# One transformer block: differential attention, multiscale pooling, gated merge and MLP

A Trainium2 kernel in Tile, and a series of changes to it. Each change is traced through the code, then its result is given.

The kernel keeps most activations transposed, with features on partitions and 512 tokens along the free dimension, and runs each weight product as three float32r matmuls per 128-row block on rounded and remainder halves of both operands. A first phase loads the input, computes the values and the norm statistics; then a loop over 8 heads runs `qk` and `attn` while a list of filler calls computes the pooling and gate projections and `merge` joins the branches. Output projection, MLP and final norm follow, with a second temporary pool `tp2` opened after `tp` is closed. SBUF pools `cp`, `big`, `wp` and `tp` hold constants, 16 KiB activation slots, weights and temporaries, and the eight PSUM banks are tags `b0` to `b7`. Tile adds the semaphores that the recorded reads and writes of each tile need, and a tag's slot passes on only after all accessors of the tile that held it.

## The reference

~~~python
import math
import jax, jax.numpy as jnp
from jax import lax
import numpy as np
D_MODEL = 1024
BATCH = 1
SEQ = 512
DEPTH = 1
N_HEADS = 8
HEAD_DIM = D_MODEL // (2 * N_HEADS)
V_DIM = 2 * HEAD_DIM
ATT_QK_WIDTH = N_HEADS * 2 * HEAD_DIM
ATT_V_WIDTH = N_HEADS * V_DIM
ROPE_DIM = HEAD_DIM // 4
ROPE_THETA = 500000.0
Q_BLOCK = 128
POOL_WINDOWS = (2, 4, 8, 16)
N_POOL_GROUPS = 4
POOL_GROUP_IN = 128
POOL_WIDTH = N_POOL_GROUPS * POOL_GROUP_IN
POOL_GROUP_OUT = D_MODEL // N_POOL_GROUPS
N_BRANCHES = 2
D_FF = 4 * D_MODEL
IN_WIDTH = 2 * ATT_QK_WIDTH + ATT_V_WIDTH + POOL_WIDTH + N_BRANCHES * D_MODEL
RMS_EPS = 1e-6
kernel_name = "hybrid_diffattn_pool_gated_block"
def lambda_init(layer_idx):
    return 0.8 - 0.6 * math.exp(-0.3 * layer_idx)
def rmsnorm(x, g):
    xf = x.astype(jnp.float32)
    y = xf * lax.rsqrt(jnp.mean(xf * xf, axis=-1, keepdims=True) + RMS_EPS)
    return (y * g.astype(jnp.float32)).astype(x.dtype)
def rope_partial(t, cos, sin):
    half = ROPE_DIM // 2
    t1 = t[..., :half]
    t2 = t[..., half:ROPE_DIM]
    rest = t[..., ROPE_DIM:]
    return jnp.concatenate([t1 * cos - t2 * sin, t2 * cos + t1 * sin, rest], axis=-1)
def diff_attention(q, k, v, positions, lam, subln_g, lam_init):
    B, S = q.shape[0], q.shape[1]
    inv_freq = ROPE_THETA ** (-jnp.arange(0, ROPE_DIM, 2, dtype=jnp.float32) / ROPE_DIM)
    ang = positions.astype(jnp.float32)[..., None] * inv_freq
    cos = jnp.cos(ang)[:, :, None, :].astype(q.dtype)
    sin = jnp.sin(ang)[:, :, None, :].astype(q.dtype)
    q = rope_partial(q.reshape(B, S, N_HEADS * 2, HEAD_DIM), cos, sin).reshape(B, S, N_HEADS, 2, HEAD_DIM)
    k = rope_partial(k.reshape(B, S, N_HEADS * 2, HEAD_DIM), cos, sin).reshape(B, S, N_HEADS, 2, HEAD_DIM)
    q = q * (HEAD_DIM ** -0.5)
    outs = []
    for i in range(S // Q_BLOCK):
        q0 = i * Q_BLOCK
        kend = q0 + Q_BLOCK
        qb = q[:, q0:kend]
        kb = k[:, :kend]
        vb = v[:, :kend]
        s = jnp.einsum('bqhcd,bkhcd->bhcqk', qb, kb).astype(jnp.float32)
        mask = jnp.arange(kend)[None, :] <= (q0 + jnp.arange(Q_BLOCK))[:, None]
        s = jnp.where(mask, s, -jnp.inf)
        p = jax.nn.softmax(s, axis=-1)
        w = p[:, :, 0] - lam * p[:, :, 1]
        outs.append(jnp.einsum('bhqk,bkhd->bqhd', w.astype(v.dtype), vb))
    o = jnp.concatenate(outs, axis=1)
    o = rmsnorm(o, subln_g) * (1.0 - lam_init)
    return o.reshape(B, S, ATT_V_WIDTH)
def multiscale_pool(u, w_pool, pool_scale):
    B, S = u.shape[0], u.shape[1]
    uf = u.astype(jnp.float32).reshape(B, S, N_POOL_GROUPS, POOL_GROUP_IN)
    c = lax.cumsum(uf, axis=1)
    idx = jnp.arange(S)
    parts = []
    for g, w in enumerate(POOL_WINDOWS):
        cg = c[:, :, g]
        c_prev = jnp.pad(cg, ((0, 0), (w, 0), (0, 0)))[:, :S]
        cnt = jnp.minimum(idx + 1, w).astype(jnp.float32)[None, :, None]
        parts.append((cg - c_prev) / cnt - uf[:, :, g])
    d = jnp.stack(parts, axis=2).astype(u.dtype)
    y = jnp.einsum('bsgc,gcd->bsgd', d, w_pool).reshape(B, S, D_MODEL)
    return y * pool_scale
def setup_inputs(seed: int = 0) -> dict:
    key = jax.random.key(seed)
    ks = jax.random.split(key, 18)
    f32 = jnp.float32
    x = jax.random.normal(ks[0], (BATCH, SEQ, D_MODEL), f32)
    offs = jax.random.randint(ks[1], (BATCH, 1), 0, 1024, dtype=jnp.int32)
    positions = (offs + jnp.arange(SEQ, dtype=jnp.int32)[None, :]).astype(jnp.int32)
    gain = lambda k, n: 1.0 + 0.02 * jax.random.normal(k, (DEPTH, n), f32)
    return {
        "x": x,
        "positions": positions,
        "norm_attn_g": gain(ks[2], D_MODEL),
        "w_in": jax.random.normal(ks[3], (DEPTH, D_MODEL, IN_WIDTH), f32) * D_MODEL ** -0.5,
        "lam_q1": 0.1 * jax.random.normal(ks[4], (DEPTH, HEAD_DIM), f32),
        "lam_k1": 0.1 * jax.random.normal(ks[5], (DEPTH, HEAD_DIM), f32),
        "lam_q2": 0.1 * jax.random.normal(ks[6], (DEPTH, HEAD_DIM), f32),
        "lam_k2": 0.1 * jax.random.normal(ks[7], (DEPTH, HEAD_DIM), f32),
        "subln_g": gain(ks[8], V_DIM),
        "w_pool": jax.random.normal(ks[9], (DEPTH, N_POOL_GROUPS, POOL_GROUP_IN, POOL_GROUP_OUT), f32) * POOL_GROUP_IN ** -0.5,
        "pool_scale": 1.0 + 0.1 * jax.random.normal(ks[10], (DEPTH, D_MODEL), f32),
        "w_out": jax.random.normal(ks[11], (DEPTH, D_MODEL, D_MODEL), f32) * D_MODEL ** -0.5,
        "norm_mlp_g": gain(ks[12], D_MODEL),
        "w_up": jax.random.normal(ks[13], (DEPTH, D_MODEL, D_FF), f32) * D_MODEL ** -0.5,
        "w_down": jax.random.normal(ks[14], (DEPTH, D_FF, D_MODEL), f32) * D_FF ** -0.5,
        "final_norm_g": 1.0 + 0.02 * jax.random.normal(ks[15], (D_MODEL,), f32),
    }
def reference(x, positions, norm_attn_g, w_in, lam_q1, lam_k1, lam_q2, lam_k2, subln_g,
              w_pool, pool_scale, w_out, norm_mlp_g, w_up, w_down, final_norm_g):
    B, S = x.shape[0], x.shape[1]
    splits = np.cumsum([ATT_QK_WIDTH, ATT_QK_WIDTH, ATT_V_WIDTH, POOL_WIDTH]).tolist()
    for l in range(DEPTH):
        lam_init = lambda_init(l)
        h = rmsnorm(x, norm_attn_g[l])
        u = h @ w_in[l]
        u_q, u_k, u_v, u_pool, u_gate = jnp.split(u, splits, axis=-1)
        q = u_q.reshape(B, S, N_HEADS, 2, HEAD_DIM)
        k = u_k.reshape(B, S, N_HEADS, 2, HEAD_DIM)
        v = u_v.reshape(B, S, N_HEADS, V_DIM)
        lam = (jnp.exp(jnp.sum(lam_q1[l].astype(jnp.float32) * lam_k1[l].astype(jnp.float32)))
               - jnp.exp(jnp.sum(lam_q2[l].astype(jnp.float32) * lam_k2[l].astype(jnp.float32)))
               + lam_init)
        a = diff_attention(q, k, v, positions, lam, subln_g[l], lam_init)
        p = multiscale_pool(u_pool, w_pool[l], pool_scale[l])
        gates = jax.nn.sigmoid(u_gate.reshape(B, S, N_BRANCHES, D_MODEL))
        merged = gates[:, :, 0] * a + gates[:, :, 1] * p
        x = x + (merged @ w_out[l]).astype(x.dtype)
        h2 = rmsnorm(x, norm_mlp_g[l])
        z = jnp.square(jax.nn.relu(h2 @ w_up[l]))
        x = x + (z @ w_down[l]).astype(x.dtype)
    return rmsnorm(x, final_norm_g)
_drawn_inputs = setup_inputs
def setup_inputs(seed=0):
    import zlib
    import numpy as np
    out = dict(_drawn_inputs(seed))
    spreads = {}
    factors = {'norm_attn_g': 3.165,
     'lam_k1': 4.54,
     'lam_q2': 4.817,
     'subln_g': 18.518,
     'norm_mlp_g': 10.309,
     'final_norm_g': 22.911,
     'pool_scale': 2.833}
    for name, (base, spread) in spreads.items():
        noise = np.random.default_rng([zlib.crc32(name.encode()), seed]).standard_normal(out[name].shape)
        drawn = base * np.exp(spread * noise) if base else spread * noise
        out[name] = __import__('jax').numpy.asarray(drawn.astype(out[name].dtype))
    for name, factor in factors.items():
        out[name] = (out[name] * factor).astype(out[name].dtype)
    return out
~~~

## The kernel

This version passes the check below.

~~~python
import math
from contextlib import ExitStack
import numpy as np
import concourse.bass as bass
import concourse.tile as tile
from concourse import mybir
from concourse._compat import with_exitstack
from concourse.masks import make_identity
F32 = mybir.dt.float32
F32R = mybir.dt.float32r
I32 = mybir.dt.int32
AF = mybir.ActivationFunctionType
ALU = mybir.AluOpType
AX = mybir.AxisListType
P = 128
S = 512
D = 1024
NK = D // P
H = 8
NT = S // P
EPS = 1e-6
NCON = 313
LAM_INIT = 0.8 - 0.6 * math.exp(-0.3 * 0)
WINDOWS = (2, 4, 8, 16)
NEG = -3.0e38
MAGIC = 1.5 * 2.0**23
INV_FREQ = (1.0, 0.1939227432012558, 0.03760603070259094, 0.007292664609849453, 0.0014142135623842478,
            0.00027424818836152554, 5.3182957344688475e-05, 1.0313385246263351e-05)
def _pieces(v, n, bits=11):
    out = []
    for _ in range(n):
        e = math.floor(math.log2(abs(v)))
        q = 2.0 ** (e - bits + 1)
        p = math.floor(v / q) * q
        out.append(p)
        v -= p
    out.append(float(np.float32(v)))
    return out
SWAP = list(range(8, 16)) + list(range(0, 8)) + list(range(16, 32))
LAG = (2, 5, 7, 10, 12, 14, 15, 20)
@with_exitstack
def block_kernel(ctx, tc, xT, pos, consts, w_in, w_v, w_pool, w_out, w_up, w_dn, out):
    nc = tc.nc
    V, A, G, T = nc.vector, nc.scalar, nc.gpsimd, nc.tensor
    EXPLN = "natural_log_exp_and_others"
    A.preload_act_table_set(EXPLN)
    def after(later, earlier):
        tc.add_manual_dep(
            later.ins, earlier.ins.name,
            mybir.DependencyInfo(mybir.DependencyClass.NoSync, mybir.DependencyReason.DATA), reason="issue order",
        )
    ctx1 = ExitStack()
    cp = ctx.enter_context(tc.tile_pool(name="cp", bufs=1))
    big = ctx.enter_context(tc.tile_pool(name="big", bufs=1))
    wp = ctx.enter_context(tc.tile_pool(name="wp", bufs=1))
    tp = ctx1.enter_context(tc.tile_pool(name="tp", bufs=1))
    ps = ctx.enter_context(tc.tile_pool(name="ps", bufs=1, space=bass.MemoryType.PSUM))
    def bank(i, name):
        return ps.tile([P, S], F32, tag=f"b{i}", name=name)
    class Rot:
        def __init__(self, ids):
            self.ids, self.n = ids, 0
        def __call__(self, name):
            b = bank(self.ids[self.n % len(self.ids)], name)
            self.n += 1
            return b
    def B16(slot, dt, name):
        return big.tile([P, NK, S], dt, tag=f"s{slot}", name=name)
    def tmp(tag, name, shape=(P, S), dt=F32, bufs=2):
        return tp.tile(list(shape), dt, tag=tag, name=name, bufs=bufs)
    def f(ap):
        return ap.bitcast(F32)
    def load_w(src, name, nsplit=1, parts=None):
        raw = wp.tile([P, 1024], F32, tag="wr", name=f"wr_{name}", bufs=3)
        if nsplit == 1:
            nc.sync.dma_start(out=raw, in_=src)
        else:
            w = 1024 // nsplit
            for i in range(nsplit)[parts or slice(None)]:
                nc.sync.dma_start(out=raw[:, i * w : (i + 1) * w], in_=src[:, i * w : (i + 1) * w])
        hi = wp.tile([P, 1024], F32R, tag="wh", name=f"wh_{name}", bufs=4)
        lo = wp.tile([P, 1024], F32R, tag="wl", name=f"wl_{name}", bufs=4)
        return raw, hi, lo
    def split_w(raw, hi, lo, sl=slice(0, 1024), eng=None):
        ins = A.copy(out=hi[:, sl], in_=raw[:, sl])
        (eng or G).tensor_tensor(out=lo[:, sl], in0=raw[:, sl], in1=f(hi)[:, sl], op=ALU.subtract)
        return ins
    def get_w(src, name, eng=None):
        raw, hi, lo = load_w(src, name)
        split_w(raw, hi, lo, eng=eng)
        return hi, lo
    def mm3(acc, hi, lo, rh, rl):
        for k in range(NK):
            c = slice(k * P, (k + 1) * P)
            T.matmul(acc, lhsT=hi[:, c], rhs=rh[:, k, :], start=k == 0, stop=False)
            T.matmul(acc, lhsT=hi[:, c], rhs=rl[:, k, :], start=False, stop=False)
        for k in range(NK):
            c = slice(k * P, (k + 1) * P)
            T.matmul(acc, lhsT=lo[:, c], rhs=rh[:, k, :], start=False, stop=k == NK - 1)
    con = cp.tile([P, NCON], F32, name="con")
    g1c, g2c, gfc, pscc = (con[:, 8 * i : 8 * i + 8] for i in range(4))
    wv0 = load_w(w_v[0, 0], "v0_0", 2, slice(0, 1))
    nc.sync.dma_start(out=g1c, in_=consts[:, 0:8])
    invc = con[:, 32:40]
    rcc = con[:, 40:56]
    lamv = con[:, 56:312].rearrange("p (a d) -> p a d", a=4)
    subc = con[:, 312:313]
    posi = cp.tile([P, NT], I32, name="posi")
    xh = B16(0, F32R, "xh")
    xl = B16(1, F32R, "xl")
    ident = cp.tile([P, P], F32, name="ident")
    make_identity(nc, ident)
    onesr = cp.tile([P, P], F32R, name="onesr")
    ones = f(onesr)
    G.memset(ones, 1.0)
    eps = cp.tile([P, 1], F32, name="eps")
    G.memset(eps, EPS)
    mask = cp.tile([P, S], F32, name="mask")
    G.memset(mask, 0.0)
    G.affine_select(
        out=mask[:, 384:512], in_=mask[:, 384:512], pattern=[[-1, P]],
        compare_op=ALU.is_ge, fill=NEG, base=0, channel_multiplier=1,
    )
    warm = bank(7, "warm")
    for _ in range(8):
        T.matmul(warm[:, :P], lhsT=ones, rhs=ones, start=True, stop=True)
    ssx = tmp("y", "ssx", bufs=1)
    vh = B16(2, F32R, "vh")
    vl = B16(3, F32R, "vl")
    rcol = cp.tile([P, NT, 2], F32, name="rcol")
    rb = cp.tile([P, S], F32, name="rb")
    gt0 = tmp("g", "gx0", (P, 4, S), bufs=1)
    def xprep(k):
        xt = gt0[:, k % 4, :]
        nc.sync.dma_start(out=xt, in_=xT[k])
        A.activation(out=xh[:, k, :], in_=xt, func=AF.Copy, scale=g1c[:, k : k + 1])
        V.scalar_tensor_tensor(
            out=xl[:, k, :], in0=xt, scalar=g1c[:, k : k + 1], in1=f(xh)[:, k, :],
            op0=ALU.mult, op1=ALU.subtract,
        )
    def xsquare(k):
        xt = gt0[:, k % 4, :]
        if k == 0:
            ins = A.activation(out=ssx, in_=xt, func=AF.Square)
        else:
            sq = tmp("sq", f"sq{k}")
            ins = A.activation(out=sq, in_=xt, func=AF.Square)
            G.tensor_tensor(out=ssx, in0=ssx, in1=sq, op=ALU.add)
        return ins
    def rsqrt(dst, src, t, n):
        A.activation(out=dst, in_=src, func=AF.Ln, scale=1.0 / n, bias=eps)
        A.activation(out=dst, in_=dst, func=AF.Exp, scale=-0.5)
        A.activation(out=t, in_=dst, func=AF.Square, scale=1.0 / math.sqrt(n))
        V.scalar_tensor_tensor(out=t, in0=src, scalar=n * EPS, in1=t, op0=ALU.add, op1=ALU.mult)
        V.scalar_tensor_tensor(out=dst, in0=t, scalar=-3.0, in1=dst, op0=ALU.add, op1=ALU.mult)
    for n in range(2):
        accs = [bank(4 * n + t, f"v{n}_{t}") for t in range(NT)]
        for kk in range(4):
            if n == 0:
                xprep(2 * kk)
            if n == 0 and kk == 0:
                raw, hi, lo = wv0
                nc.sync.dma_start(out=raw[:, 512:], in_=w_v[0, 0, :, 512:])
            else:
                raw, hi, lo = load_w(w_v[n, kk], f"v{n}_{kk}", 2 if n == 0 else 1)
            for k2 in range(2):
                if n == 0 and k2 == 1:
                    xprep(2 * kk + 1)
                sl = slice(k2 * 512, k2 * 512 + 512)
                split = split_w(raw, hi, lo, sl, eng=V)
                k = 2 * kk + k2
                for t in range(NT):
                    tsl = slice(t * P, t * P + P)
                    T.matmul(accs[t], lhsT=xh[:, k, tsl], rhs=hi[:, sl], start=k == 0, stop=False)
                    T.matmul(accs[t], lhsT=xh[:, k, tsl], rhs=lo[:, sl], start=False, stop=False)
                    T.matmul(accs[t], lhsT=xl[:, k, tsl], rhs=hi[:, sl], start=False, stop=k == NK - 1)
                if n == 0:
                    after(xsquare(k), split)
        if n == 0:
            pr = bank(4, "pr")
            T.matmul(pr, lhsT=ones, rhs=ssx, start=True, stop=True)
            rsqrt(rb, pr, tmp("sq", "nt1"), D)
            A.mul(out=rb, in_=rb, mul=-0.5)
            pc = bank(5, "pc")
            for t in range(NT):
                T.matmul(pc[:, 2 * t : 2 * t + 2], lhsT=ssx[:, t * P : t * P + P], rhs=ones[:, 0:2], start=True, stop=True)
            rct = cp.tile([P, NT, 2], F32, name="rct")
            rsqrt(rcol, pc[:, 0:8].rearrange("p (a b) -> p a b", a=NT), rct, D)
            A.mul(out=rcol, in_=rcol, mul=-0.5)
        for t in range(NT):
            vd = [v_[:, 4 * n : 4 * n + 4, t * P : t * P + P] for v_ in (vh, f(vh), vl)]
            av = accs[t].rearrange("p (h d) -> p h d", h=4)
            A.activation(out=vd[0], in_=av, func=AF.Copy, scale=rcol[:, t, 0:1])
            V.scalar_tensor_tensor(
                out=vd[2], in0=av, scalar=rcol[:, t, 0:1], in1=vd[1],
                op0=ALU.mult, op1=ALU.subtract,
            )
    nc.sync.dma_start(out=con[:, 8:], in_=consts[:, 8:])
    nc.sync.dma_start(out=posi, in_=pos)
    lpr = tmp("pb", "lpr", (P, 2, 64), bufs=1)
    V.tensor_tensor(out=lpr, in0=lamv[:, 0:2, :], in1=lamv[:, 2:4, :], op=ALU.mult)
    lsum = cp.tile([P, 2], F32, name="lsum")
    V.reduce_sum(out=lsum, in_=lpr, axis=AX.X)
    A.activation(out=lsum, in_=lsum, func=AF.Exp)
    lvec = cp.tile([P, 2], F32, name="lvec")
    G.memset(lvec[:, 0:1], 1.0)
    V.tensor_tensor(out=lvec[:, 1:2], in0=lsum[:, 1:2], in1=lsum[:, 0:1], op=ALU.subtract)
    V.tensor_scalar(out=lvec[:, 1:2], in0=lvec[:, 1:2], scalar1=-LAM_INIT, scalar2=None, op0=ALU.add)
    V.tensor_scalar(out=subc, in0=subc, scalar1=-0.5 * (1.0 - LAM_INIT), scalar2=None, op0=ALU.mult)
    sh = [P, NT, 8]
    posf = cp.tile([P, NT], F32, name="posf")
    V.tensor_copy(out=posf, in_=posi)
    r_ = cp.tile(sh, F32, name="r_")
    k_ = cp.tile(sh, F32, name="k_")
    kh_ = cp.tile(sh, F32, name="kh_")
    V.tensor_tensor(
        out=r_, in0=posf.rearrange("p (t o) -> p t o", o=1).to_broadcast(sh),
        in1=invc.rearrange("p (o f) -> p o f", o=1).to_broadcast(sh), op=ALU.mult,
    )
    def rnd(dst, src, scale):
        V.tensor_scalar(out=dst, in0=src, scalar1=scale, scalar2=MAGIC, op0=ALU.mult, op1=ALU.add)
        V.tensor_scalar(out=dst, in0=dst, scalar1=-MAGIC, scalar2=None, op0=ALU.add)
    def submul(kk, c):
        V.scalar_tensor_tensor(out=r_, in0=kk, scalar=-c, in1=r_, op0=ALU.mult, op1=ALU.add)
    TP = 2.0 * math.pi
    rnd(k_, r_, 1.0 / (TP * 4096))
    rnd(kh_, k_, 1.0 / 512)
    V.tensor_scalar(out=kh_, in0=kh_, scalar1=512.0, scalar2=None, op0=ALU.mult)
    V.tensor_tensor(out=k_, in0=k_, in1=kh_, op=ALU.subtract)
    for c in _pieces(TP * 4096, 3):
        submul(kh_, c)
        submul(k_, c)
    rnd(k_, r_, 1.0 / TP)
    for c in _pieces(TP, 2):
        submul(k_, c)
    arg = cp.tile([P, 2, NT, 8], F32, name="arg")
    V.tensor_scalar(out=k_, in0=r_, scalar1=-1.0, scalar2=math.pi, op0=ALU.mult, op1=ALU.add)
    V.tensor_tensor(out=kh_, in0=r_, in1=k_, op=ALU.min)
    V.tensor_scalar(out=k_, in0=r_, scalar1=-1.0, scalar2=-math.pi, op0=ALU.mult, op1=ALU.add)
    V.tensor_tensor(out=arg[:, 1], in0=kh_, in1=k_, op=ALU.max)
    V.tensor_scalar(out=k_, in0=r_, scalar1=-1.0, scalar2=None, op0=ALU.mult)
    V.tensor_tensor(out=k_, in0=k_, in1=r_, op=ALU.max)
    V.tensor_scalar(out=arg[:, 0], in0=k_, scalar1=-1.0, scalar2=math.pi / 2, op0=ALU.mult, op1=ALU.add)
    sn = A.activation(out=arg, in_=arg, func=AF.Sin)
    after(A.preload_act_table_set(EXPLN), sn)
    tabs = []
    for i, fill in ((0, 1.0), (1, 0.0)):
        tk = tmp("q1", f"rt{i}", (P, NT, 2, 8, 8))
        G.memset(tk, fill)
        for c in range(2):
            for x_ in range(2):
                sc = -1.0 if (i == 1 and x_ == 0) else 1.0
                V.tensor_scalar(out=tk[:, :, c, x_, :], in0=arg[:, i], scalar1=sc, scalar2=None, op0=ALU.mult)
        pt = bank((0, 1)[i], f"pt{i}")
        for t in range(NT):
            T.transpose(out=pt[:, t * P : t * P + P], in_=tk[:, t].rearrange("p c x f -> p (c x f)"), identity=ident)
        tab = cp.tile([P, S], F32, name=f"tab{i}")
        V.tensor_tensor(out=tab, in0=pt, in1=rb, op=ALU.mult)
        tabs.append(tab)
    cosR, sinR = tabs
    acc = Rot((0, 1, 2))
    sbk = Rot((3, 4))
    tbk = Rot((5, 6))
    obk = Rot((7,))
    mh, ml = vh, vl
    wt_all = big.tile([P, 2, NT, S], F32R, tag="s4", name="wt")
    def rope(acc_, name):
        q1 = tmp("q1", f"q1{name}")
        V.tensor_tensor(out=q1, in0=acc_, in1=cosR, op=ALU.mult)
        sw = tmp("sw", f"sw{name}")
        V.stream_shuffle(out=sw, in_=acc_, mask=SWAP)
        G.tensor_tensor(out=sw, in0=sw, in1=sinR, op=ALU.mult)
        V.tensor_tensor(out=q1, in0=q1, in1=sw, op=ALU.add)
        return q1
    def proj(m, name, eng=None):
        hi, lo = get_w(w_in[m], name, eng)
        a_ = acc(name)
        mm3(a_, hi, lo, xh, xl)
        return a_
    lo_, hi_ = slice(0, 64), slice(64, 128)
    kzs = [cp.tile([P, 2, S], F32R, name=f"kz{i}") for i in range(2)]
    for kz in kzs:
        G.memset(f(kz)[hi_, 0, :], 0.0)
        G.memset(f(kz)[lo_, 1, :], 0.0)
    def qk(h):
        qs = tp.tile([P, 2, S], F32R, tag="qs", name=f"qs{h}", bufs=2)
        ks = tp.tile([P, 2, S], F32R, tag="ks", name=f"ks{h}", bufs=2)
        kz = kzs[h % 2]
        q = rope(proj(h, f"q{h}", V), f"q{h}")
        for c, own, oth in ((0, lo_, hi_), (1, hi_, lo_)):
            A.copy(out=qs[own, c, :], in_=q[own])
            V.tensor_tensor(out=qs[oth, c, :], in0=q[own], in1=f(qs)[own, c, :], op=ALU.subtract)
        k = rope(proj(8 + h, f"k{h}", V), f"k{h}")
        for c, own, oth in ((0, lo_, hi_), (1, hi_, lo_)):
            A.copy(out=kz[own, c, :], in_=k[own])
        for c, own, oth in ((0, lo_, hi_), (1, hi_, lo_)):
            A.copy(out=ks[oth, c, :], in_=f(kz)[own, c, :])
            G.tensor_tensor(out=ks[own, c, :], in0=k[own], in1=f(kz)[own, c, :], op=ALU.subtract)
        return qs, ks, kz
    def attn(h, qs, ks, kz):
        wt = wt_all
        for i in range(NT):
            N = (i + 1) * P
            qsl = slice(i * P, i * P + P)
            pr = tmp(f"p{i}", f"p{h}_{i}", (P, 2, N), bufs=1)
            st = tmp("st", f"st{h}_{i}", (P, 6), bufs=3)
            for c in range(2):
                s_ = sbk(f"s{h}_{i}_{c}")
                T.matmul(s_[:, :N], lhsT=qs[:, c, qsl], rhs=ks[:, c, :N], start=True, stop=False)
                T.matmul(s_[:, :N], lhsT=qs[:, c, qsl], rhs=kz[:, c, :N], start=False, stop=True)
                V.tensor_tensor_reduce(
                    out=pr[:, c, :N], in0=s_[:, :N], in1=mask[:, S - N :], scale=-0.125, scalar=-NEG,
                    op0=ALU.add, op1=ALU.min, accum_out=st[:, c : c + 1],
                )
                A.activation(out=pr[:, c, :N], in_=pr[:, c, :N], func=AF.Exp, scale=-1.0,
                             bias=st[:, c : c + 1], accum_out=st[:, 2 + c : 3 + c])
            V.reciprocal(out=st[:, 4:6], in_=st[:, 2:4])
            V.tensor_tensor(out=st[:, 4:6], in0=st[:, 4:6], in1=lvec, op=ALU.mult)
            A.activation(out=pr[:, 1, :N], in_=pr[:, 1, :N], func=AF.Copy, scale=st[:, 5:6])
            V.scalar_tensor_tensor(out=pr[:, 0, :N], in0=pr[:, 0, :N], scalar=st[:, 4:5], in1=pr[:, 1, :N],
                                   op0=ALU.mult, op1=ALU.add)
            t_ = tbk(f"t{h}_{i}")
            for j in range(i + 1):
                T.transpose(out=t_[:, j * P : j * P + P], in_=pr[:, 0, j * P : j * P + P], identity=ident)
            tv = t_[:, :N].rearrange("p (j q) -> p j q", q=P)
            A.copy(out=wt[:, 0, : i + 1, qsl], in_=tv)
            V.tensor_tensor(out=wt[:, 1, : i + 1, qsl], in0=tv, in1=f(wt)[:, 0, : i + 1, qsl], op=ALU.subtract)
        o_ = obk(f"o{h}")
        n = 0
        for vv, ww in ((vh, 0), (vl, 0), (vh, 1)):
            for j in range(NT):
                T.matmul(o_[:, j * P :], lhsT=vv[:, h, j * P : j * P + P], rhs=wt[:, ww, j, j * P :], start=n == 0, stop=n == 11,
                         skip_group_check=True)
                n += 1
        o = tmp("o", f"o{h}", bufs=2)
        A.copy(out=o, in_=o_)
        sqh = tmp("sqh", f"sqh{h}", dt=F32R, bufs=1)
        A.activation(out=sqh, in_=o_, func=AF.Square)
        sql = tmp("y", f"sql{h}", dt=F32R, bufs=1)
        sq = tmp("sq", f"sqo{h}")
        (V if h == H - 1 else G).tensor_tensor(out=sq, in0=o, in1=o, op=ALU.mult)
        (V if h == H - 1 else G).tensor_tensor(out=sql, in0=sq, in1=f(sqh), op=ALU.subtract)
        ss = obk(f"ss{h}")
        T.matmul(ss, lhsT=onesr, rhs=sqh, start=True, stop=False)
        T.matmul(ss, lhsT=onesr, rhs=sql, start=False, stop=True)
        y = tmp("y", f"y{h}", bufs=1)
        rsqrt(y, ss, sq, P)
        if h == H - 1:
            return o, y
        V.scalar_tensor_tensor(out=o, in0=o, scalar=subc, in1=y, op0=ALU.mult, op1=ALU.mult)
        return o, None
    def pool(g):
        w = WINDOWS[g]
        a_ = proj(24 + g, f"u{g}")
        pad = tmp("u", f"u{g}", (P, 16 + S), bufs=1)
        G.memset(pad[:, :16], 0.0)
        u = pad[:, 16:]
        V.tensor_tensor(out=u, in0=a_, in1=rb, op=ALU.mult)
        bufs_ = [tmp("pa", f"pa{g}", (P, 16 + S), bufs=1), tmp("pb", f"pb{g}", (P, 16 + S), bufs=1)]
        for b_ in bufs_[:g]:
            G.memset(b_[:, :16], 0.0)
        cur, s_ = pad, 1
        n = 0
        while s_ < w:
            nxt = bufs_[n % 2]
            G.tensor_tensor(out=nxt[:, 16:], in0=cur[:, 16:], in1=cur[:, 16 - s_ : 16 + S - s_], op=ALU.add)
            cur, s_, n = nxt, 2 * s_, n + 1
        win = cur[:, 16:]
        d = bufs_[n % 2][:, 16:]
        V.scalar_tensor_tensor(out=d, in0=win, scalar=1.0 / w, in1=u, op0=ALU.mult, op1=ALU.subtract)
        V.tensor_tensor(out=d[:, :w], in0=win[:, :w], in1=rcc[:, :w], op=ALU.mult)
        V.tensor_tensor(out=d[:, :w], in0=d[:, :w], in1=u[:, :w], op=ALU.subtract)
        dh = tmp("dh", f"dh{g}", dt=F32R, bufs=1)
        dl = tmp("dl", f"dl{g}", dt=F32R, bufs=1)
        A.copy(out=dh, in_=d)
        V.tensor_tensor(out=dl, in0=d, in1=f(dh), op=ALU.subtract)
        wr = tmp("sq", f"wpr{g}", (P, 256))
        nc.sync.dma_start(out=wr, in_=w_pool[:, g, :])
        wph = wt_all[:, 0, 2, 0:256]
        wpl = wt_all[:, 1, 2, 0:256]
        A.copy(out=wph, in_=wr)
        V.tensor_tensor(out=wpl, in0=wr, in1=f(wph), op=ALU.subtract)
        return dh, dl, wph, wpl
    def gate(m, name, dst):
        a_ = proj(m, name, V)
        V.tensor_tensor(out=dst, in0=a_, in1=rb, op=ALU.mult)
    def merge(h, a, sa, sp, dh, dl, wph, wpl):
        a, y = a
        if y is not None:
            V.scalar_tensor_tensor(out=a, in0=a, scalar=subc, in1=sa, op0=ALU.mult, op1=ALU.mult)
            V.tensor_tensor(out=a, in0=a, in1=y, op=ALU.mult)
        else:
            G.tensor_tensor(out=a, in0=a, in1=sa, op=ALU.mult)
        p_ = acc(f"pp{h}")
        c = slice((h % 2) * P, (h % 2) * P + P)
        T.matmul(p_, lhsT=wph[:, c], rhs=dh, start=True, stop=False)
        T.matmul(p_, lhsT=wph[:, c], rhs=dl, start=False, stop=False)
        T.matmul(p_, lhsT=wpl[:, c], rhs=dh, start=False, stop=True)
        V.scalar_tensor_tensor(out=sp, in0=p_, scalar=pscc[:, h : h + 1], in1=sp, op0=ALU.mult, op1=ALU.mult)
        V.tensor_tensor(out=a, in0=a, in1=sp, op=ALU.add)
        A.copy(out=mh[:, h, :], in_=a)
        V.tensor_tensor(out=ml[:, h, :], in0=a, in1=f(mh)[:, h, :], op=ALU.subtract)
    state = {}
    def filler_list():
        for g in range(4):
            def p_(g=g):
                state["gt", g] = tmp("g", f"g{g}", (P, 4, S), bufs=1)
                state["p", g] = pool(g)
            yield p_
            for i in range(4):
                h = 2 * g + i // 2
                def g_(g=g, i=i, h=h):
                    gate((28, 36)[i % 2] + h, ("ga", "gp")[i % 2] + str(h), state["gt", g][:, i])
                    if i == 3:
                        gt = state["gt", g]
                        sg = A.activation(out=gt, in_=gt, func=AF.Sigmoid)
                        after(A.preload_act_table_set(EXPLN), sg)
                yield g_
    fillers = list(filler_list())
    nf = 0
    outs = {}
    cur = qk(0)
    for h in range(H):
        outs[h] = attn(h, *cur)
        cur = qk(h + 1) if h < H - 1 else None
        while nf < LAG[h]:
            fillers[nf]()
            nf += 1
            if nf % 5 == 0:
                g = nf // 5 - 1
                gt = state["gt", g]
                for i in range(2):
                    merge(2 * g + i, outs[2 * g + i], gt[:, 2 * i], gt[:, 2 * i + 1], *state["p", g])
    ctx1.close()
    tp = ctx.enter_context(tc.tile_pool(name="tp2", bufs=1))
    x1 = B16(0, F32, "x1")
    gh = B16(1, F32R, "x1gh")
    gl = tp.tile([P, NK, S], F32R, name="x1gl")
    acc = Rot(tuple(range(8)))
    ssx2 = tmp("ssx", "ssx2", bufs=1)
    for m in range(NK):
        xt = tmp("xr", f"xres{m}", bufs=4)
        nc.sync.dma_start(out=xt, in_=xT[m])
        hi, lo = get_w(w_out[m], f"o{m}")
        a_ = acc(f"po{m}")
        mm3(a_, hi, lo, mh, ml)
        V.tensor_tensor(out=x1[:, m, :], in0=a_, in1=xt, op=ALU.add)
        A.activation(out=gh[:, m, :], in_=x1[:, m, :], func=AF.Copy, scale=g2c[:, m : m + 1])
        V.scalar_tensor_tensor(out=gl[:, m, :], in0=x1[:, m, :], scalar=g2c[:, m : m + 1], in1=f(gh)[:, m, :],
                               op0=ALU.mult, op1=ALU.subtract)
        if m == 0:
            A.activation(out=ssx2, in_=x1[:, m, :], func=AF.Square)
        else:
            sq = tmp("sq", f"sq2_{m}")
            A.activation(out=sq, in_=x1[:, m, :], func=AF.Square)
            G.tensor_tensor(out=ssx2, in0=ssx2, in1=sq, op=ALU.add)
    rb2 = tmp("rb2", "rb2", bufs=1)
    def norm2():
        pr2 = acc("pr2")
        T.matmul(pr2, lhsT=ones, rhs=ssx2, start=True, stop=True)
        rsqrt(rb2, pr2, tmp("sq", "nt2"), D)
        A.mul(out=rb2, in_=rb2, mul=-0.5)
    zpad = tp.tile([P, NK, S], F32R, name="zp")
    zslots = [(2, 3), (4, None), (2, 3), (4, None)]
    zt = []
    def up(q):
        zh = B16(zslots[q][0], F32R, f"zh{q}")
        zl = B16(zslots[q][1], F32R, f"zl{q}") if zslots[q][1] else zpad
        zt.append((zh, zl))
        for m in range(8):
            hi, lo = get_w(w_up[q * 8 + m], f"up{q}_{m}")
            a_ = acc(f"pu{q}_{m}")
            mm3(a_, hi, lo, gh, gl)
            if q == 0 and m == 0:
                norm2()
            y = tmp("q1", f"y{q}_{m}")
            V.tensor_tensor(out=y, in0=a_, in1=rb2, op=ALU.mult)
            V.scalar_tensor_tensor(out=y, in0=y, scalar=0.0, in1=y, op0=ALU.max, op1=ALU.mult)
            A.copy(out=zh[:, m, :], in_=y)
            V.tensor_tensor(out=zl[:, m, :], in0=y, in1=f(zh)[:, m, :], op=ALU.subtract)
    def down(q):
        zh, zl = zt[q]
        for m in range(NK):
            hi, lo = get_w(w_dn[m, q], f"dn{q}_{m}")
            a_ = acc(f"pd{q}_{m}")
            mm3(a_, hi, lo, zh, zl)
            V.tensor_tensor(out=x1[:, m, :], in0=a_, in1=x1[:, m, :], op=ALU.add)
    up(0)
    up(1)
    down(0)
    up(2)
    down(1)
    up(3)
    down(2)
    V.tensor_scalar(out=gfc, in0=gfc, scalar1=-0.5, scalar2=None, op0=ALU.mult)
    zh, zl = zt[3]
    NF = 4
    HS = S // 2
    ssx3 = tmp("ssx", "ssx3", bufs=1)
    def finish(m, a_, t0, t1):
        xs = x1[:, m, t0:t1]
        V.tensor_tensor(out=xs, in0=a_, in1=xs, op=ALU.add)
        sq = tmp("sq", f"sq3_{m}_{t0}")[:, : t1 - t0]
        if m == NK - 1:
            A.activation(out=sq, in_=xs, func=AF.Square)
            return sq
        if m == 0:
            A.activation(out=ssx3[:, t0:t1], in_=xs, func=AF.Square)
        else:
            A.activation(out=sq, in_=xs, func=AF.Square)
            G.tensor_tensor(out=ssx3[:, t0:t1], in0=ssx3[:, t0:t1], in1=sq, op=ALU.add)
        A.activation(out=xs, in_=xs, func=AF.Copy, scale=gfc[:, m : m + 1])
    ws = []
    for m in range(NK):
        hi, lo = get_w(w_dn[m, 3], f"dn3_{m}")
        if m < NF:
            a_ = acc(f"pd3_{m}")
            mm3(a_, hi, lo, zh, zl)
            finish(m, a_, 0, S)
        else:
            ws.append((m, hi, lo))
    rbf = tmp("y", "rbf", bufs=1)
    for t0 in (0, HS):
        t1 = t0 + HS
        for m, hi, lo in ws:
            a_ = acc(f"pd3_{m}_{t0}")[:, :HS]
            mm3(a_, hi, lo, zh[:, :, t0:t1], zl[:, :, t0:t1])
            sq = finish(m, a_, t0, t1)
        pf = acc(f"pf{t0}")[:, :HS]
        T.matmul(pf, lhsT=ones, rhs=ssx3[:, t0:t1], start=True, stop=False)
        T.matmul(pf, lhsT=ones, rhs=sq, start=False, stop=True)
        rsqrt(rbf[:, t0:t1], pf, tmp("sq", f"nt{t0}")[:, :HS], D)
        yo = tmp("yo", f"yo{t0}", (P, NK, HS), bufs=1)
        for m in (0, 1, 2, 3, 4, 6, 5, 7):
            if m == NK - 1:
                V.scalar_tensor_tensor(out=yo[:, m], in0=x1[:, m, t0:t1], scalar=gfc[:, m : m + 1],
                                       in1=rbf[:, t0:t1], op0=ALU.mult, op1=ALU.mult)
            else:
                (G if m in (2, 5) else V).tensor_tensor(
                    out=yo[:, m], in0=x1[:, m, t0:t1], in1=rbf[:, t0:t1], op=ALU.mult)
        for m0, m1 in ((0, 1), (1, 3), (3, 6), (6, 8)):
            nc.sync.dma_start(out=out[m0:m1, :, t0:t1].rearrange("m p t -> p m t"), in_=yo[:, m0:m1])
def kernel(x, positions, norm_attn_g, w_in, lam_q1, lam_k1, lam_q2, lam_k2, subln_g,
           w_pool, pool_scale, w_out, norm_mlp_g, w_up, w_down, final_norm_g):
    import concourse.bacc as bacc
    from concourse.bass_utils import run_bass_kernel_spmd
    a = np.asarray
    c = np.ascontiguousarray
    def col(v):
        return c(a(v).reshape(-1, P).T)
    def mtiles(w):
        k, m = w.shape
        return c(w.reshape(k // P, P, m // P, P).transpose(2, 1, 0, 3).reshape(m // P, P, k))
    w_in0 = a(w_in)[0]
    inv = np.array(INV_FREQ, np.float32)
    lam4 = np.stack([a(lam_q1)[0], a(lam_q2)[0], a(lam_k1)[0], a(lam_k2)[0]])
    wd = a(w_down)[0].reshape(4, 8, P, 8, P).transpose(3, 0, 2, 1, 4).reshape(8, 4, P, 1024)
    con = np.concatenate(
        [col(a(v).reshape(-1)) for v in (norm_attn_g, norm_mlp_g, final_norm_g, pool_scale)]
        + [np.broadcast_to(v.astype(np.float32), (P, v.size)) for v in (
            inv, np.float32(1) / np.arange(1, 17, dtype=np.float32), lam4.reshape(-1))]
        + [col(a(subln_g)[0])], axis=1)
    arrays = {
        "xT": c(a(x)[0].T.reshape(NK, P, S)),
        "pos": c(a(positions)[0].reshape(NT, P).T),
        "consts": c(con),
        "w_in": mtiles(w_in0),
        "w_v": c(w_in0[:, 2048:3072].reshape(4, 2, P, 2, 512).transpose(3, 0, 2, 1, 4).reshape(2, 4, P, 1024)),
        "w_pool": c(a(w_pool)[0].transpose(1, 0, 2)),
        "w_out": mtiles(a(w_out)[0]),
        "w_up": mtiles(a(w_up)[0]),
        "w_dn": c(wd),
    }
    nc = bacc.Bacc("TRN2", target_bir_lowering=False, num_devices=1)
    args = [
        nc.dram_tensor(n, v.shape, mybir.dt.from_np(v.dtype), kind="ExternalInput").ap()
        for n, v in arrays.items()
    ]
    args.append(nc.dram_tensor("out", (NK, P, S), F32, kind="ExternalOutput").ap())
    with tile.TileContext(nc, schedule_with_timeline_sim=True) as tc:
        block_kernel(tc, *args)
    r = run_bass_kernel_spmd(nc, [arrays], core_ids=[0])
    o = r.results[0]["out"].reshape(D, S)
    return c(o.T)[None]
~~~

## The check

Each version is built for the chip and then run in the instruction-level simulator with its race detector on. The run must end, and the outputs must be finite and agree with the reference within bounds. A version can fail by a data race (a PSUM bank conflict among them), a semaphore race, a deadlock, NaN or inf, wrong values, a read of memory that it has not written, or a refusal by the build. The simulator fills memory that was never written with NaN and refuses most reads of bytes that still belong to an earlier tile. Tile gives a tile its slot at its first write; tiles of one tag take their slots in the order in which the code first writes them, while other ready work may be reordered; a deadlock over slots is found when the kernel is built.

## Change 1, to the kernel above

~~~diff
--- before.py
+++ after.py
@@ -110,9 +110,10 @@
     xl = B16(1, F32R, "xl")
     ident = cp.tile([P, P], F32, name="ident")
     make_identity(nc, ident)
+    ones = cp.tile([P, P], F32, name="ones")
+    G.memset(ones, 1.0)
     onesr = cp.tile([P, P], F32R, name="onesr")
-    ones = f(onesr)
-    G.memset(ones, 1.0)
+    G.memset(f(onesr), 1.0)
     eps = cp.tile([P, 1], F32, name="eps")
     G.memset(eps, EPS)
     mask = cp.tile([P, S], F32, name="mask")
@@ -278,36 +279,31 @@
         mm3(a_, hi, lo, xh, xl)
         return a_
     lo_, hi_ = slice(0, 64), slice(64, 128)
-    kzs = [cp.tile([P, 2, S], F32R, name=f"kz{i}") for i in range(2)]
-    for kz in kzs:
-        G.memset(f(kz)[hi_, 0, :], 0.0)
-        G.memset(f(kz)[lo_, 1, :], 0.0)
     def qk(h):
         qs = tp.tile([P, 2, S], F32R, tag="qs", name=f"qs{h}", bufs=2)
         ks = tp.tile([P, 2, S], F32R, tag="ks", name=f"ks{h}", bufs=2)
-        kz = kzs[h % 2]
+        kf = tp.tile([P, S], F32R, tag="kf", name=f"kf{h}", bufs=2)
         q = rope(proj(h, f"q{h}", V), f"q{h}")
         for c, own, oth in ((0, lo_, hi_), (1, hi_, lo_)):
             A.copy(out=qs[own, c, :], in_=q[own])
             V.tensor_tensor(out=qs[oth, c, :], in0=q[own], in1=f(qs)[own, c, :], op=ALU.subtract)
         k = rope(proj(8 + h, f"k{h}", V), f"k{h}")
+        A.copy(out=kf, in_=k)
         for c, own, oth in ((0, lo_, hi_), (1, hi_, lo_)):
-            A.copy(out=kz[own, c, :], in_=k[own])
-        for c, own, oth in ((0, lo_, hi_), (1, hi_, lo_)):
-            A.copy(out=ks[oth, c, :], in_=f(kz)[own, c, :])
-            G.tensor_tensor(out=ks[own, c, :], in0=k[own], in1=f(kz)[own, c, :], op=ALU.subtract)
-        return qs, ks, kz
-    def attn(h, qs, ks, kz):
+            A.copy(out=ks[oth, c, :], in_=f(kf)[own])
+            G.tensor_tensor(out=ks[own, c, :], in0=k[own], in1=f(kf)[own], op=ALU.subtract)
+        return qs, ks, kf
+    def attn(h, qs, ks, kf):
         wt = wt_all
         for i in range(NT):
             N = (i + 1) * P
             qsl = slice(i * P, i * P + P)
             pr = tmp(f"p{i}", f"p{h}_{i}", (P, 2, N), bufs=1)
             st = tmp("st", f"st{h}_{i}", (P, 6), bufs=3)
-            for c in range(2):
+            for c, own in ((0, lo_), (1, hi_)):
                 s_ = sbk(f"s{h}_{i}_{c}")
                 T.matmul(s_[:, :N], lhsT=qs[:, c, qsl], rhs=ks[:, c, :N], start=True, stop=False)
-                T.matmul(s_[:, :N], lhsT=qs[:, c, qsl], rhs=kz[:, c, :N], start=False, stop=True)
+                T.matmul(s_[:, :N], lhsT=qs[own, c, qsl], rhs=kf[own, :N], start=False, stop=True)
                 V.tensor_tensor_reduce(
                     out=pr[:, c, :N], in0=s_[:, :N], in1=mask[:, S - N :], scale=-0.125, scalar=-NEG,
                     op0=ALU.add, op1=ALU.min, accum_out=st[:, c : c + 1],
~~~

The change gives `ones` its own F32 tile and replaces the zero-padded `kzs` pair with a compact `kf` tile, so the second score matmul contracts only the 64 `own` partitions. Two things are to be checked: whether the two matmuls into `s_` together sum exactly the intended `qs`, `ks` and `kf` products, and whether each `kf` slot keeps its contents until the last read in `attn`.

For c = 0, `own` is `lo_`, partitions 0–63. There `qs` holds rounded q and `ks` holds `k[own]` minus `f(kf)[own]`; on `oth`, `qs` holds the remainder of q and `ks` the rounded k copied from `f(kf)[own]`. The first matmul, with `start=True`, contracts 128 partitions into rounded q times remainder k plus remainder q times rounded k. The second contracts `qs[own, c, qsl]` with `kf[own, :N]`, both starting at partition 0, or at 64 for c = 1, which gives rounded q times rounded k. It covers the same columns with `start=False`, so it adds. Each of the three products is summed once.

Tag `kf` has 2 slots of 2 KiB. A head's tile is written by `A.copy(out=kf, in_=k)`, then read in `qk(h)` and by 8 matmuls of `attn(h)`. The loop calls `attn(h)` before `qk(h + 1)`, so the tile of head h + 2 waits only for accessors that the code places ahead of it. The contents last, and no circle can form. Space falls too: 8 KiB of `kzs` leave, 4.5 KiB arrive.

Verdict: it passes the check.

Result: the version passed the check.

## Change 2, on top of change 1

~~~diff
--- before.py
+++ after.py
@@ -279,6 +279,10 @@
         mm3(a_, hi, lo, xh, xl)
         return a_
     lo_, hi_ = slice(0, 64), slice(64, 128)
+    kzs = [cp.tile([P, 2, S], F32R, name=f"kz{i}") for i in range(2)]
+    for kz in kzs:
+        G.memset(f(kz)[hi_, 0, :], 0.0)
+        G.memset(f(kz)[lo_, 1, :], 0.0)
     def qk(h):
         qs = tp.tile([P, 2, S], F32R, tag="qs", name=f"qs{h}", bufs=2)
         ks = tp.tile([P, 2, S], F32R, tag="ks", name=f"ks{h}", bufs=2)
@@ -332,7 +336,7 @@
         A.copy(out=o, in_=o_)
         sqh = tmp("sqh", f"sqh{h}", dt=F32R, bufs=1)
         A.activation(out=sqh, in_=o_, func=AF.Square)
-        sql = tmp("y", f"sql{h}", dt=F32R, bufs=1)
+        sql = tmp("sql", f"sql{h}", dt=F32R, bufs=1)
         sq = tmp("sq", f"sqo{h}")
         (V if h == H - 1 else G).tensor_tensor(out=sq, in0=o, in1=o, op=ALU.mult)
         (V if h == H - 1 else G).tensor_tensor(out=sql, in0=sq, in1=f(sqh), op=ALU.subtract)
~~~

The change adds back the two `kzs` tiles with their memsets, beside the `kf` tiles that `attn` reads, and moves `sql` from tag `y` to its own tag. Two things are to be checked: whether `kzs`, `kf` and the new `sql` slot fit in SBUF with all the other live pools, and whether `y` and `sql` keep their contents until their last reads.

Per partition, `big` holds 5 slots of 16 KiB, 80 in all, and `wp` holds 11 slots of 4 KiB, 44. In `cp`, the two `kzs` tiles take 8 KiB; `tab0`, `tab1`, `mask` and `rb` take 8; `ident`, `ones` and `onesr` take 1.5; `con` takes 1.22. That is over 18.7, and these three pools reach 142.7.

`tp` then counts, in KiB, `p0`–`p3` 10, `g` 8, `qs` and `ks` 16, `kf` 4, the two-slot tags `sq`, `q1`, `sw`, `o` 16, the single-slot tags `y`, `sqh`, `sql`, `dh`, `dl` 10, and `u`, `pa`, `pb` 6.19: over 70.1. By the Trainium skill's "SBUF — State Buffer" about 208 KiB are usable, which leaves at most about 65.3. The pool is short by more than 4 KiB.

`sql` is read by the second `ss` matmul, and `y` by the multiply in `attn` or, for the last head, in `merge`. Each has its own slot, released after those reads, so contents are not at risk. The build stops where `tp` is to be placed.

Verdict: the build refuses it.

Result: the version was refused by the build.

~~~text
ValueError: Not enough space for pool "tp" with 70.28125 kb per partition, max_allocated=0 in MemoryType.SB. There was 64.25 kb per partition left
  Pool allocated at kernel.py:56
  line 581, in kernel: block_kernel(tc, *args)
~~~

## Change 3, on top of change 1

~~~diff
--- before.py
+++ after.py
@@ -110,10 +110,9 @@
     xl = B16(1, F32R, "xl")
     ident = cp.tile([P, P], F32, name="ident")
     make_identity(nc, ident)
-    ones = cp.tile([P, P], F32, name="ones")
+    onesr = cp.tile([P, P], F32R, name="onesr")
+    ones = f(onesr)
     G.memset(ones, 1.0)
-    onesr = cp.tile([P, P], F32R, name="onesr")
-    G.memset(f(onesr), 1.0)
     eps = cp.tile([P, 1], F32, name="eps")
     G.memset(eps, EPS)
     mask = cp.tile([P, S], F32, name="mask")
@@ -332,7 +331,7 @@
         A.copy(out=o, in_=o_)
         sqh = tmp("sqh", f"sqh{h}", dt=F32R, bufs=1)
         A.activation(out=sqh, in_=o_, func=AF.Square)
-        sql = tmp("y", f"sql{h}", dt=F32R, bufs=1)
+        sql = tmp("sql", f"sql{h}", dt=F32R, bufs=1)
         sq = tmp("sq", f"sqo{h}")
         (V if h == H - 1 else G).tensor_tensor(out=sq, in0=o, in1=o, op=ALU.mult)
         (V if h == H - 1 else G).tensor_tensor(out=sql, in0=sq, in1=f(sqh), op=ALU.subtract)
~~~

The change makes `ones` an F32 view of `onesr` again, filled by one memset, and gives `sql` a tag of its own instead of sharing `y`. Two things are to be checked: whether the memset through `ones` is ordered before every matmul that reads `ones` or `onesr`, and whether the added `sql` slot fits in SBUF beside the other live pools.

`ones = f(onesr)` is a view of the one tile `onesr`, and `G.memset(ones, 1.0)` fills all its 128 columns. The readers come later in the code: the 8 `warm` matmuls, `pr`, `pc` with `ones[:, 0:2]`, the two `lhsT=onesr` matmuls of each head, `pr2` and `pf`. The view and the tile name the same bytes, so Tile records each matmul as a read of what the memset wrote and orders TensorE behind GpSimd by a semaphore. Every reader sees 1.0.

In KiB, `big` takes 80 and `wp` 44. `cp` takes 8 for `tab0`, `tab1`, `mask`, `rb`, 1 for `ident` and `onesr`, 1.22 for `con` and under 1 for its small tiles: at most 11.3. `tp` takes `p0`–`p3` 10, `g` 8, `qs` and `ks` 16, `kf` 4, `sq`, `q1`, `sw`, `o` 16, `y`, `sqh`, `sql`, `dh`, `dl` 10, `u`, `pa`, `pb` 6.19 and `st` 0.1: 70.3. The sum, under 206, stays below the roughly 208 KiB of the Trainium skill's "SBUF — State Buffer". The slot fits.

Verdict: it passes the check.

Result: the version passed the check.
